# A change to a kernel

A Trainium2 kernel in raw Bass. Each change is traced through the code before it is run; then its result is given, and at the end why.

## The reference

~~~python
import jax, jax.numpy as jnp
from jax import lax
import numpy as np
D_MODEL = 1024
BATCH = 1
SEQ = 512
DEPTH = 2
CHUNK = 128
SGU_GROUPS = 8
SGU_WIDTH = D_MODEL
SGU_GROUP_DIM = SGU_WIDTH // SGU_GROUPS
SB_HEADS = 8
SB_HEAD_DIM = 128
SB_WIDTH = SB_HEADS * SB_HEAD_DIM
Q_BLOCK = 128
D_FF = 4 * D_MODEL
CONV_WIDTH = 3
N_MOD = 6
EPS = 1e-6
IN_COLS = 2 * SGU_WIDTH + 3 * SB_WIDTH + 2 * D_MODEL
kernel_name = "hybrid_sgu_stickbreaking_convffn_trunk"
def _rmsnorm(x, g):
    xf = x.astype(jnp.float32)
    y = xf * lax.rsqrt(jnp.mean(xf * xf, axis=-1, keepdims=True) + EPS)
    return (y * g.astype(jnp.float32)).astype(x.dtype)
def _layernorm(x, g):
    xf = x.astype(jnp.float32)
    mu = jnp.mean(xf, axis=-1, keepdims=True)
    var = jnp.mean(jnp.square(xf - mu), axis=-1, keepdims=True)
    return ((xf - mu) * lax.rsqrt(var + EPS) * g.astype(jnp.float32)).astype(x.dtype)
def _modulate(h, shift, scale):
    return h * (1.0 + scale[:, None, :]) + shift[:, None, :]
def _chunked_sgu(u, v, g_sgu, w_spatial, b_spatial):
    b, s, _ = v.shape
    vn = _layernorm(v, g_sgu)
    vc = vn.reshape(b, s // CHUNK, CHUNK, SGU_GROUPS, SGU_GROUP_DIM)
    causal = jnp.tril(jnp.ones((CHUNK, CHUNK), dtype=bool))
    w_masked = jnp.where(causal[None], w_spatial, 0.0).astype(v.dtype)
    f = jnp.einsum('gts,bcsgd->bctgd', w_masked, vc)
    f = f + jnp.transpose(b_spatial, (1, 0)).astype(v.dtype)[None, None, :, :, None]
    return u * f.reshape(b, s, SGU_WIDTH)
def _stick_breaking_attention(q, k, v):
    b, h, s, dh = q.shape
    nb = s // Q_BLOCK
    scale = SB_HEAD_DIM ** -0.5
    qf = q.astype(jnp.float32) * scale
    kf = k.astype(jnp.float32)
    vf = v.astype(jnp.float32)
    outs = []
    for i in range(nb):
        kv_len = (i + 1) * Q_BLOCK
        qb = qf[:, :, i * Q_BLOCK:kv_len]
        z = jnp.einsum('bhqd,bhkd->bhqk', qb, kf[:, :, :kv_len])
        q_pos = i * Q_BLOCK + jnp.arange(Q_BLOCK)
        mask = jnp.arange(kv_len)[None, :] < q_pos[:, None]
        log_1m_beta = jnp.where(mask, jax.nn.log_sigmoid(-z), 0.0)
        suffix = lax.cumsum(log_1m_beta, axis=3, reverse=True)
        attn = jnp.exp(jnp.where(mask, z + suffix, -jnp.inf))
        outs.append(jnp.einsum('bhqk,bhkd->bhqd', attn, vf[:, :, :kv_len]))
    out = jnp.concatenate(outs, axis=2)
    out = jnp.transpose(out, (0, 2, 1, 3)).reshape(b, s, h * dh)
    return out.astype(v.dtype)
def _token_mixer(h, w_in, g_sgu, w_spatial, b_spatial, w_a_out, w_b_out, w_o):
    b, s, _ = h.shape
    proj = h @ w_in
    split_at = np.cumsum([SGU_WIDTH, SGU_WIDTH, SB_WIDTH, SB_WIDTH, SB_WIDTH, D_MODEL])
    u_a, v_a, q_b, k_b, v_b, gate_a, gate_b = jnp.split(proj, split_at, axis=-1)
    y_a = _chunked_sgu(jax.nn.gelu(u_a, approximate=False), jax.nn.gelu(v_a, approximate=False),
                       g_sgu, w_spatial, b_spatial) @ w_a_out
    to_heads = lambda t: jnp.transpose(t.reshape(b, s, SB_HEADS, SB_HEAD_DIM), (0, 2, 1, 3))
    y_b = _stick_breaking_attention(to_heads(q_b), to_heads(k_b), to_heads(v_b)) @ w_b_out
    merged = jax.nn.sigmoid(gate_a) * y_a + jax.nn.sigmoid(gate_b) * y_b
    return merged @ w_o
def _conv_ffn(h, w_up, conv_w, conv_b, w_down):
    s = h.shape[1]
    up = h @ w_up
    up_p = jnp.pad(up, ((0, 0), (CONV_WIDTH - 1, 0), (0, 0)))
    conv = conv_b[None, None, :]
    for kk in range(CONV_WIDTH):
        conv = conv + conv_w[kk][None, None, :] * up_p[:, kk:kk + s, :]
    a, bval = jnp.split(conv, 2, axis=-1)
    return (jax.nn.gelu(a, approximate=True) * bval) @ w_down
def setup_inputs(seed: int = 0) -> dict:
    key = jax.random.key(seed)
    ks = jax.random.split(key, 20)
    L, D = DEPTH, D_MODEL
    nrm = lambda k, shape, sc: jax.random.normal(k, shape, jnp.float32) * sc
    return {
        "x": nrm(ks[0], (BATCH, SEQ, D), 1.0),
        "c": nrm(ks[1], (BATCH, D), 1.0),
        "w_ada": nrm(ks[2], (L, D, N_MOD * D), 0.1 * D ** -0.5),
        "b_ada": nrm(ks[3], (L, N_MOD * D), 0.05),
        "g_pre_mix": 1.0 + nrm(ks[4], (L, D), 0.05),
        "g_post_mix": 1.0 + nrm(ks[5], (L, D), 0.05),
        "g_pre_ffn": 1.0 + nrm(ks[6], (L, D), 0.05),
        "g_post_ffn": 1.0 + nrm(ks[7], (L, D), 0.05),
        "w_in": nrm(ks[8], (L, D, IN_COLS), D ** -0.5),
        "g_sgu": 1.0 + nrm(ks[9], (L, SGU_WIDTH), 0.05),
        "w_spatial": nrm(ks[10], (L, SGU_GROUPS, CHUNK, CHUNK), CHUNK ** -0.5),
        "b_spatial": 1.0 + nrm(ks[11], (L, SGU_GROUPS, CHUNK), 0.1),
        "w_a_out": nrm(ks[12], (L, SGU_WIDTH, D), SGU_WIDTH ** -0.5),
        "w_b_out": nrm(ks[13], (L, SB_WIDTH, D), SB_WIDTH ** -0.5),
        "w_o": nrm(ks[14], (L, D, D), D ** -0.5),
        "w_up": nrm(ks[15], (L, D, 2 * D_FF), D ** -0.5),
        "conv_w": nrm(ks[16], (L, CONV_WIDTH, 2 * D_FF), CONV_WIDTH ** -0.5),
        "conv_b": nrm(ks[17], (L, 2 * D_FF), 0.02),
        "w_down": nrm(ks[18], (L, D_FF, D), D_FF ** -0.5),
    }
def reference(x, c, w_ada, b_ada, g_pre_mix, g_post_mix, g_pre_ffn, g_post_ffn,
              w_in, g_sgu, w_spatial, b_spatial, w_a_out, w_b_out, w_o,
              w_up, conv_w, conv_b, w_down):
    c_act = jax.nn.silu(c)
    for l in range(DEPTH):
        mod = c_act @ w_ada[l] + b_ada[l]
        shift_m, scale_m, gate_m, shift_f, scale_f, gate_f = jnp.split(mod, N_MOD, axis=-1)
        h = _modulate(_rmsnorm(x, g_pre_mix[l]), shift_m, scale_m)
        y = _token_mixer(h, w_in[l], g_sgu[l], w_spatial[l], b_spatial[l],
                         w_a_out[l], w_b_out[l], w_o[l])
        x = x + (1.0 + gate_m)[:, None, :] * _rmsnorm(y, g_post_mix[l])
        h = _modulate(_rmsnorm(x, g_pre_ffn[l]), shift_f, scale_f)
        y = _conv_ffn(h, w_up[l], conv_w[l], conv_b[l], w_down[l])
        x = x + (1.0 + gate_f)[:, None, :] * _rmsnorm(y, g_post_ffn[l])
    return x
_drawn_inputs = setup_inputs
def setup_inputs(seed=0):
    import zlib
    import numpy as np
    out = dict(_drawn_inputs(seed))
    spreads = {}
    factors = {}
    for name, (base, spread) in spreads.items():
        noise = np.random.default_rng([zlib.crc32(name.encode()), seed]).standard_normal(out[name].shape)
        drawn = base * np.exp(spread * noise) if base else spread * noise
        out[name] = __import__('jax').numpy.asarray(drawn.astype(out[name].dtype))
    for name, factor in factors.items():
        out[name] = (out[name] * factor).astype(out[name].dtype)
    return out
~~~

## The kernel

This version passes the check below. Parts that the changes do not touch are left out, as marked.

~~~python
from contextlib import ExitStack
import concourse.bass as bass
from concourse import mybir
F32 = mybir.dt.float32
F32R = mybir.dt.float32r
BF16 = mybir.dt.bfloat16
ALU = mybir.AluOpType
ACT = mybir.ActivationFunctionType
P = 128
D = 1024
S = 512
DEPTH = 2
KT = D // P
NC = S // P
HEADS = 8
DFF = 4 * D
QUARTERS = 4
PAIRS = DFF // P
SCALE = float(P) ** -0.5
EPS = 1e-6
HALF = S // 2
U_V = 0
U_U = U_V + KT
U_HEAD = U_U + KT
U_GA = U_HEAD + 4 * HEADS
U_GB = U_GA + KT
U_O = U_GB + 2 * KT
U_FFN = U_O + KT
UPQ = PAIRS // QUARTERS
FQ = 2 * UPQ + KT
# ... lines 31 to 36 stand in the diff
        return k, slice(0, S)
    return 4 + k % 4, half(0 if k < 8 else 1)
C_BADA = 0
# ... lines 40 to 44 left out
C_CB = 88
# ... lines 46 to 49 left out
ADA_FIRST = 16
ADA_IN = MODS - ADA_FIRST
ADA_USES = ADA_IN + 1 + ADA_FIRST
def half(hf):
    return slice(hf * HALF, (hf + 1) * HALF)
def n_keys(j):
    return S - P * j
def build(nc, xT, cvec, w_stream, w_ada, cols_d, w_sp, b_sp, outT):
    with ExitStack() as ctx:
        def sb(name, shape, dt=F32):
            return ctx.enter_context(nc.sbuf_tensor(name, shape, dt))
        def sem(name):
            return ctx.enter_context(nc.semaphore(name))
        X = sb("X", [P, KT, S])
        HH, HL = sb("HH", [P, KT, S], F32R), sb("HL", [P, KT, S], F32R)
        AH, AL = sb("AH", [P, KT, S], F32R), sb("AL", [P, KT, S], F32R)
        OH, OL = sb("OH", [P, KT, S], F32R), sb("OL", [P, KT, S], F32R)
        M = sb("M", [P, KT, S])
        raw = sb("raw", [P, RAW, D])
        WH, WL = sb("WH", [P, RING, KT, P], F32R), sb("WL", [P, RING, KT, P], F32R)
        SC = sb("SC", [P, 14 * S], F32R)
        T = sb("T", [P, 5, S])
        ada = sb("ada", [P, D])
        cact = sb("cact", [P, D])
        cols = sb("cols", [P, DEPTH * COLS])
        mod = sb("mod", [P, DEPTH * MODS])
        acc = sb("acc", [P, ADA_FIRST])
        coef = sb("coef", [P, 3, KT])
# ... lines 78 to 84 stand in the diff
        mv = sb("mv", [P, NC, 2])
        rstd = sb("rstd", [P, NC])
        off = {j: sum(n_keys(i) for i in range(j)) for j in range(NC)}
        SPH = {j: SC[:, off[j]:off[j] + n_keys(j)] for j in range(NC)}
        SPL = {j: SC[:, 1280 + off[j]:1280 + off[j] + n_keys(j)] for j in range(NC)}
        ATH = {j: SPH[0] if j == 0 else SC[:, 2560 + off[j] - S:2560 + off[j] - S + n_keys(j)] for j in range(NC)}
# ... lines 91 to 95 left out
        Y_BANKS, X_BANKS = (6, 5), (7, 6)
        GA_BANKS = (0, 1, 2, 4)
        GB_BANKS = (5, 6, 7, 3)
        ps = [ctx.enter_context(nc.psum_tensor(f"ps{i}", [P, S], F32)) for i in range(8)]
        w_landed = [sem(f"w_landed{i}") for i in range(RAW)]
        w_hi, w_split, unit_done = sem("w_hi"), sem("w_split"), sem("unit_done")
        half_done = sem("half_done")
        x_landed, cols_landed, c_landed = sem("x_landed"), sem("cols_landed"), sem("c_landed")
        ada_landed, ada_used, ada_first = sem("ada_landed"), sem("ada_used"), sem("ada_first")
        ada0_landed = [sem(f"ada0_landed{i}") for i in range(3)]
        c_ready = sem("c_ready")
# ... lines 107 to 114 stand in the diff
        q_evac, k_evac, vb_evac, ao_evac = sem("q_evac"), sem("k_evac"), sem("vb_evac"), sem("ao_evac")
        q_split, k_split, vb_tr, vb_split = sem("q_split"), sem("k_split"), sem("vb_tr"), sem("vb_split")
        z_done, ln1p, sp_ready, sfx = sem("z_done"), sem("ln1p"), sem("sp_ready"), sem("sfx")
        arg_masked, attn32, attn_ready = sem("arg_masked"), sem("attn32"), sem("attn_ready")
# ... lines 119 to 127 stand in the diff
        def next_layer(l, size, k):
            return nc.s_assert_within(l * size + k + size, size, DEPTH * size - 1,
                                      skip_runtime_bounds_check_because="only where l + 1 is a layer")
        def col(l, c):
# ... lines 132 to 144 stand in the diff
                for s in range(RAW):
                    sp.wait_ge(w_split, i * RAW + (s + 1))
                    sp.dma_start(raw[:, s], w_stream[bass.ds(i * RAW + (s + RAW), 1)].rearrange("o p n -> (o p) n")
                                 ).then_inc(w_landed[s], 16)
            sp.wait_ge(x_new, (DEPTH * 2 + 1) * 2 * KT)
            sp.dma_start(outT, X[:, :, :]).then_inc(out_landed, 16)
            sp.wait_ge(out_landed, 16)
        @block.gpsimd
        def _(pool):
            nc.gpsimd.memset(ones[:, :], 1.0).then_inc(pool_consts, 1)
# ... lines 155 to 161 stand in the diff
                    pool.wait_ge(w_hi, i * RING + (s + 1))
                    nc.gpsimd.tensor_tensor(WL[:, s].rearrange("p k n -> p (k n)"), raw[:, s % RAW],
                                            WH[:, s].rearrange("p k n -> p (k n)").bitcast(F32),
                                            ALU.subtract).then_inc(w_split, 1)
        @block.scalar
        def _(act):
            def split(l, i, n):
                act.wait_ge(w_landed[n % RAW], (l * (UNITS // RAW) + i * (RING // RAW) + (n // RAW + 1)) * 16)
                act.wait_ge(unit_done, l * UNITS + i * RING + (n + 1))
                nc.scalar.activation(WH[:, n % RING].rearrange("p k n -> p (k n)"), raw[:, n % RAW],
                                     ACT.Copy).then_inc(w_hi, 1)
            def ahead(l, i, base, s):
                split(l, i, base + s + RING)
            def ready(l, i, base, s):
                act.wait_ge(unit_done, l * UNITS + i * 4 + (base + s + 1 + RING))
            def load_ada(l, j):
                act.wait_ge(ada_used, l * ADA_USES + j + 2)
                act.dma_start(ada[:, :], w_ada[bass.ds(l * MODS + (j + ADA_FIRST), 1)].rearrange("o p n -> (o p) n")
                              ).then_inc(ada_landed, 16)
            def square(n, hf, ms):
# ... lines 182 to 215 stand in the diff
                x_root(2 * l, 1)
                shifted(2 * l, 1)
                act.wait_ge(ada_used, l * ADA_USES + 1)
                act.dma_start(ada[:, :], b_sp[bass.ds(l, 1)].to_broadcast([P, D])).then_inc(bsp_landed, 16)
# ... lines 220 to 246 left out
                def head(h, first):
                    base = U_HEAD
# ... lines 249 to 304 left out
                with act.Fori(0, KT // 2) as i:
                    for s in range(4):
                        if s % 2 == 0:
                            ready(l, i, U_GB, s)
                            act.wait_ge(merged, l * KT + i * 2 + (s // 2 + 1))
                            nc.scalar.activation(T[:, s], ps[GB_BANKS[s]][:, :], ACT.Sigmoid).then_inc(gb_sig, 1)
                        ahead(l, i, U_GB, s)
                        load_ada(l, i * 4 + (2 * HEADS + s))
                nc.scalar.preload_act_table(ACT.Sqrt)
                act.wait_ge(merged, l * KT + (KT + 2))
# ... lines 315 to 338 stand in the diff
                def tap(l, q, i, s):
                    tile = q * UPQ + i * 2 + (s // 2 + PAIRS * (s % 2))
                    act.wait_ge(g_ready, (l * QUARTERS + q) * UPQ + i * 2 + (s // 2 + 1))
                    nc.scalar.activation(T[:, s], ps[s][:, :], ACT.Identity, scale=col(l, tile + (C_CW + 4 * PAIRS)),
                                         bias=col(l, tile + C_CB)).then_inc(tap2, 1)
                def quarter(q, last):
                    with act.Fori(0, UPQ // 2) as i:
                        for s in range(4):
# ... lines 347 to 356 left out
                            if s % 2:
                                act.wait_ge(conved, ((l * QUARTERS + q) * UPQ + i * 2) * 2 + (s + 4))
                                nc.scalar.activation(T[:, s - 1], T[:, s - 1], ACT.Gelu_apprx_tanh
                                                     ).then_inc(gelued, 1)
                    if not last:
                        for i in range(KT // 4):
                            for s in range(4):
                                ahead(l, q * (FQ // 4) + (2 * UPQ // 4 + i), U_FFN, s)
# ... lines 365 to 372 stand in the diff
                    quarter(q, False)
# ... lines 374 to 388 stand in the diff
                dve.wait_ge(unit_done, l * UNITS + i * 4 + (base + s + 1 + RING))
            def hi_lo(hi, lo, src, done):
                nc.vector.tensor_copy(hi, src)
                dve.drain()
                return nc.vector.tensor_tensor(lo, src, hi.bitcast(F32), ALU.subtract).then_inc(done, 1)
            def ada_unit(l, j):
                dve.wait_ge(ada_landed, l * MODS * 16 + (j + 1) * 16)
                nc.vector.tensor_tensor_reduce(out=ada[:, :], in0=ada[:, :], in1=cact[:, :], scale=1.0, scalar=0.0,
                                               op0=ALU.mult, op1=ALU.add, accum_out=acc[:, 0:1]).then_inc(ada_used, 1)
                dve.drain()
                nc.vector.tensor_tensor(mod[:, bass.ds(l * MODS + j + ADA_FIRST, 1)], acc[:, 0:1],
                                        col(l, j + (C_BADA + ADA_FIRST)), ALU.add)
                dve.drain()
            def modulation(sh, sc, g):
                nc.vector.tensor_copy(coef[:, 2], mod[:, bass.ds(sh, KT)])
# ... lines 404 to 414 stand in the diff
                    nc.vector.scalar_tensor_tensor(out=HL[:, m, t], in0=M[:, m, t],
# ... lines 416 to 423 stand in the diff
                    if m:
                        low(m - 1)
                low(KT - 1)
                dve.drain()
            def post_coef(l, which):
                gate, g = (GATE_F, C_GPOSTF) if which else (GATE_M, C_GPOSTM)
# ... lines 430 to 437 stand in the diff
                dve.drain()
                for m in ms:
# ... lines 440 to 455 stand in the diff
                                               accum_out=acc[:, k:k + 1]).then_inc(ada_first, 1)
            dve.drain()
# ... lines 458 to 463 stand in the diff
            dve.sem_inc(a_ready, 4)
            dve.sem_inc(q_split, 1)
            dve.sem_inc(k_split, 1)
            dve.sem_inc(o_split, 1)
# ... lines 468 to 488 stand in the diff
                with dve.Fori(0, KT // 4) as i:
                    for s in range(4):
# ... lines 491 to 499 left out
                for c in range(NC):
                    ins = nc.vector.bn_aggr(mv[:, c], stats[:, c])
# ... lines 502 to 509 left out
                for c in range(NC):
                    src = M_tok[:, c].rearrange("p (g d) -> p g d", g=KT)
                    nc.vector.tensor_copy(AH[:, :, c * P:(c + 1) * P], src)
                dve.drain()
                for c in range(NC):
                    src = M_tok[:, c].rearrange("p (g d) -> p g d", g=KT)
# ... lines 516 to 520 left out
                with dve.Fori(0, KT // 4) as i:
                    for s in range(4):
# ... lines 523 to 526 left out
                        bias = ada[:, bass.ds(g * P, P)].unsqueeze(1).to_broadcast([P, NC, P])
# ... lines 528 to 586 left out
                with dve.Fori(0, KT // 2) as i:
                    for s in (1, 3):
# ... lines 589 to 597 left out
                              AL[:, bass.ds(g, 1)].rearrange("p o t -> p (o t)"), T[:, s - 1], merged)
                        ada_unit(l, i * 4 + (2 * HEADS + s - 1))
# ... lines 600 to 628 stand in the diff
                    with dve.Fori(0, UPQ // 2) as i:
                        for s in range(4):
                            tile = q * UPQ + i * 2 + (s // 2 + PAIRS * (s % 2))
                            dve.wait_ge(tap2, ((l * QUARTERS + q) * UPQ + i * 2) * 2 + (s + 1))
# ... lines 633 to 659 left out
                    if not last:
                        for m in range(KT):
                            n = q * (FQ // 4) + (2 * UPQ // 4 + m // 4)
                            ready(l, n, U_FFN, m % 4)
                            nc.vector.tensor_tensor(M[:, m], M[:, m], ps[4 + m % 2][:, :], ALU.add
                                                    ).then_inc(dn_added, 1)
                        dve.drain()
# ... lines 667 to 735 stand in the diff
                    pe.wait_ge(v_gelu, l * KT + i * 4 + (s + 1))
                    pe.wait_ge(v_copied, l * KT + i * 4 + (s + 1))
                    for c in range(NC):
# ... lines 739 to 755 stand in the diff
                def spatial(g):
                    if g >= 2:
                        pe.wait_ge(a_ready, l * KT + g - 1 + 4)
                    for c in range(NC):
                        last = mm3(ps[4 + g % 2][:, c * P:(c + 1) * P], AH[:, g, c * P:(c + 1) * P],
                                   AL[:, g, c * P:(c + 1) * P], WSH[:, g * P:(g + 1) * P],
                                   WSL[:, g * P:(g + 1) * P], True, True)
                    last.then_inc(f_done, 1)
# ... lines 764 to 773 left out
                def suffix(h, js):
                    for j in js:
                        pe.wait_ge(sp_ready, l * 32 + h * 4 + (NC - j))
                        for k in range(j, NC):
                            at = (k - j) * P
                            for part in (SPH[k], SPL[k]):
                                last = nc.tensor.matmul(ps[4 + j][:, at:n_keys(j)],
# ... lines 781 to 783 left out
                def values(h):
                    pe.wait_ge(o_split, l * HEADS + h + 1)
                    pe.wait_ge(vb_split, l * HEADS + h + 1 + 1)
                    for j in (3, 2, 1, 0):
                        pe.wait_ge(attn_ready, l * 32 + h * 4 + (NC - j))
                        out = ps[3][:, j * P:S]
                        vh, vl = VH[:, j * P:(j + 1) * P], VL[:, j * P:(j + 1) * P]
                        nc.tensor.matmul(out, vh, ATH[j], start=j == NC - 1, stop=False, skip_group_check=True)
                        nc.tensor.matmul(out, vh, ATL[j], start=False, stop=False, skip_group_check=True)
                        last = nc.tensor.matmul(out, vl, ATH[j], start=False, stop=j == 0, skip_group_check=True)
                    last.then_inc(av_done, 1)
# ... lines 795 to 800 left out
                def head(h, first):
# ... lines 802 to 823 left out
                    for c in range(NC):
                        last = nc.tensor.transpose(ps[2][:, c * P:(c + 1) * P], T[:, 2, c * P:(c + 1) * P],
# ... lines 826 to 832 left out
                for u in range(KT):
# ... lines 834 to 842 left out
                    if u == 2:
                        values(HEADS - 1)
                pe.wait_ge(o_split, l * HEADS + HEADS + 1)
                pe.sem_inc(pe_stage, 1)
                with pe.Fori(0, KT // 2) as i:
# ... lines 848 to 895 stand in the diff
    from concourse.bass_utils import run_bass_kernel_spmd as run
    a = {k: np.asarray(v) for k, v in inputs.items()}
    L = DEPTH
    def units(w):
# ... lines 900 to 904 left out
    a_out, b_out, w_o, up = flat(a["w_a_out"]), flat(a["w_b_out"]), flat(a["w_o"]), flat(a["w_up"])
    pair = lambda *w: np.stack(w, axis=2).reshape(L, -1, P, KT * P)
    up = pair(up[:, :PAIRS], up[:, PAIRS:])
# ... lines 908 to 933 left out
~~~

## The check

Each version is built for the chip and then run in the instruction-level simulator with its race detector on. The run must end, and the outputs must be finite and agree with the reference within bounds. A version can fail by a data race, a semaphore race, a deadlock, NaN or inf, wrong values, a read of memory that it has not written, or a refusal by the build. The simulator fills memory that was never written with NaN and refuses most reads of bytes that still belong to an earlier tile.

## Change 1, to the kernel above

~~~diff
--- before.py
+++ after.py
@@ -31,6 +31,7 @@
 UNITS = U_FFN + QUARTERS * FQ
 RING = 4
 RAW = 2
+POSTED = {8: (0, 1, 2), 9: (3, 4, 5), 10: (6, 7)}
 DN_ITEMS = (QUARTERS - 1) * KT + 12
 def wo_item(k):
     if k < 4:
@@ -78,7 +79,8 @@
         eps = sb("eps", [P, 1])
         ident = sb("ident", [P, P])
         ones = sb("ones", [P, P])
-        tmp_tri = sb("tmp_tri", [P, P])
+        diag = sb("diag", [P, 2, P])
+        roots = sb("roots", [P, 2, 2])
         ntri, nones = sb("ntri", [P, P], F32R), sb("nones", [P, P], F32R)
         strict, negm = sb("strict", [P, P], BF16), sb("negm", [P, P], BF16)
         stats = sb("stats", [P, NC, 2, 6])
@@ -107,8 +109,10 @@
         bsp_landed, ws_landed = sem("bsp_landed"), sem("ws_landed")
         pool_consts, dve_consts = sem("pool_consts"), sem("dve_consts")
         ws_split = sem("ws_split")
-        xsq, xsum, xroot, xnorm, h_hi, h_ready = (sem(n) for n in ("xsq", "xsum", "xroot", "xnorm", "h_hi", "h_ready"))
-        y_sumsq, y_sum, y_root, x_new = (sem(n) for n in ("y_sumsq", "y_sum", "y_root", "x_new"))
+        xsq, xsum, xroot, x_inv, x_bc = (sem(n) for n in ("xsq", "xsum", "xroot", "x_inv", "x_bc"))
+        xnorm, h_hi, h_ready = sem("xnorm"), sem("h_hi"), sem("h_ready")
+        y_sq, y_acc, y_root, y_inv, y_bc = (sem(n) for n in ("y_sq", "y_acc", "y_root", "y_inv", "y_bc"))
+        x_new = sem("x_new")
         v_gelu, v_tr, v_copied = sem("v_gelu"), sem("v_tr"), sem("v_copied")
         ln_var, ln_root, vn_ready = sem("ln_var"), sem("ln_root"), sem("vn_ready")
         u_gelu, f_done, a_ready = sem("u_gelu"), sem("f_done"), sem("a_ready")
@@ -119,9 +123,9 @@
         av_done, o_split = sem("av_done"), sem("o_split")
         ga_sig, ga_used = sem("ga_sig"), sem("ga_used")
         gb_sig, merged = sem("gb_sig"), sem("merged")
-        wo_sq, wo_evac, wo_acc = sem("wo_sq"), sem("wo_evac"), sem("wo_acc")
+        wo_evac = sem("wo_evac")
         tap2, conved, gelued, g_ready = sem("tap2"), sem("conved"), sem("gelued"), sem("g_ready")
-        dn_added, dn_sq, dn_acc = sem("dn_added"), sem("dn_sq"), sem("dn_acc")
+        dn_added = sem("dn_added")
         out_landed = sem("out_landed")
         act_stage, dve_stage, pe_stage = sem("act_stage"), sem("dve_stage"), sem("pe_stage")
         block = ctx.enter_context(nc.Block())
@@ -132,13 +136,12 @@
             return cols[:, bass.ds(l * COLS + c, 1)]
         @block.sync
         def _(sp):
+            sp.dma_start(X[:, :, :], xT).then_inc(x_landed, 16)
             for k in range(ADA_FIRST):
                 if k >= 3:
                     sp.wait_ge(ada_first, k - 2)
                 sp.dma_start(ADA0[k % 3], w_ada[k]).then_inc(ada0_landed[k % 3], 16)
                 if k == 2:
-                    sp.dma_start(X[:, :, :], xT).then_inc(x_landed, 16)
-                if k == 8:
                     for n in range(RAW):
                         sp.dma_start(raw[:, n], w_stream[n]).then_inc(w_landed[n], 16)
             with sp.Fori(0, (DEPTH * UNITS - RAW) // RAW) as i:
@@ -155,7 +158,7 @@
             pool.wait_ge(pool_consts, 1)
             nc.gpsimd.affine_select(out=ident[:, :], in_=ones[:, :], pattern=[[-1, P]], compare_op=ALU.is_equal,
                                     fill=0.0, base=0, channel_multiplier=1)
-            nc.gpsimd.affine_select(out=tmp_tri[:, :], in_=ones[:, :], pattern=[[-1, P]], compare_op=ALU.is_ge,
+            nc.gpsimd.affine_select(out=diag[:, 0], in_=ones[:, :], pattern=[[-1, P]], compare_op=ALU.is_ge,
                                     fill=0.0, base=0, channel_multiplier=1).then_inc(pool_consts, 1)
             with pool.Fori(0, DEPTH * UNITS // RING) as i:
                 for s in range(RING):
@@ -182,34 +185,34 @@
                 for m in ms:
                     act.wait_ge(x_new, (n * 2 + hf) * KT + (m + 1))
                     nc.scalar.activation(M[:, m, half(hf)], X[:, m, half(hf)], ACT.Square).then_inc(xsq, 1)
-            def root(bank, hf, summed, rooted, count):
-                act.wait_ge(summed, count)
-                b = ps[bank][:, half(hf)]
-                nc.scalar.activation(b, b, ACT.Sqrt, bias=eps[:, 0:1], scale=1.0 / D).then_inc(rooted, 1)
+            def root(bank, hf, which, rooted):
+                nc.scalar.activation(roots[:, which], ps[bank][:, hf * HALF:hf * HALF + 2], ACT.Sqrt,
+                                     bias=eps[:, 0:1], scale=1.0 / D).then_inc(rooted, 1)
             def x_root(n, hf):
-                root(X_BANKS[hf], hf, xsum, xroot, n * 2 + (hf + 1))
+                act.wait_ge(xsum, n * 2 + (hf + 1))
+                root(X_BANKS[hf], hf, 0, xroot)
             def y_root_of(n, hf):
-                root(Y_BANKS[hf], hf, y_sum, y_root, n * 2 + (hf + 1))
-            def shifted(n, hf):
+                act.wait_ge(y_acc, n * 12 + (8 + 4 * hf + 2))
+                root(Y_BANKS[hf], hf, 1, y_root)
+            def shifted(n, hf, between=None):
                 for m in range(KT):
+                    if m == 4 and between:
+                        between()
                     act.wait_ge(xnorm, (n * 2 + hf) * KT + (m + 1))
                     nc.scalar.activation(HH[:, m, half(hf)], M[:, m, half(hf)], ACT.Identity,
                                          bias=coef[:, 2, m:m + 1]).then_inc(h_hi, 1)
-            def begin_layer(l):
-                for n in range(RING):
-                    split(l, 0, n)
-                square(2 * l, 0, range(KT))
-                x_root(2 * l, 0)
-                shifted(2 * l, 0)
             act.sem_inc(wo_evac, 2)
             act.dma_start(cact[:, :], cvec.to_broadcast([P, D])).then_inc(c_landed, 16)
             act.dma_start(cols[:, :], cols_d).then_inc(cols_landed, 16)
             act.wait_ge(c_landed, 16)
             nc.scalar.activation(cact[:, :], cact[:, :], ACT.Silu).then_inc(c_ready, 1)
+            act.wait_ge(x_landed, 16)
             act.wait_ge(dve_consts, 1)
-            act.sem_inc(act_stage, 1)
-            act.wait_ge(ada_first, ADA_FIRST)
-            begin_layer(0)
+            square(0, 0, range(KT))
+            x_root(0, 0)
+            for n in range(RING):
+                split(0, 0, n)
+            shifted(0, 0)
             act.sem_inc(act_stage, 1)
             with act.Fori(0, DEPTH) as l:
                 square(2 * l, 1, range(KT))
@@ -315,24 +318,21 @@
                 def wo_out(k):
                     u, cols_ = wo_item(k)
                     if 4 <= k < 8:
-                        act.wait_ge(half_done, l * 16 + (k + 1))
+                        act.wait_ge(half_done, l * 8 + (k - 4 + 1))
                     else:
                         ready(l, u // 4, U_O, u % 4)
-                    act.wait_ge(wo_acc, l * 12 + (k + 1))
-                    nc.scalar.activation(T[:, k % 2, cols_], ps[k % 2][:, cols_], ACT.Square).then_inc(wo_sq, 1)
+                    act.wait_ge(y_acc, l * 24 + (k + 1))
+                    nc.scalar.activation(T[:, k % 2, cols_], ps[k % 2][:, cols_], ACT.Square).then_inc(y_sq, 1)
                     nc.scalar.activation(M[:, u, cols_], ps[k % 2][:, cols_], ACT.Copy).then_inc(wo_evac, 1)
                     if not 4 <= k < 8:
                         ahead(l, u // 4, U_O, u % 4)
-                for k in range(8):
+                for k in range(12):
                     wo_out(k)
-                y_root_of(2 * l, 0)
-                for k, ms in ((8, (0,)), (9, (1, 2)), (10, (3, 4)), (11, ())):
-                    wo_out(k)
-                    square(2 * l + 1, 0, ms)
-                y_root_of(2 * l, 1)
-                square(2 * l + 1, 0, (5, 6, 7))
+                    if k == 7:
+                        y_root_of(2 * l, 0)
+                    square(2 * l + 1, 0, POSTED.get(k, ()))
                 x_root(2 * l + 1, 0)
-                shifted(2 * l + 1, 0)
+                shifted(2 * l + 1, 0, lambda: y_root_of(2 * l, 1))
                 square(2 * l + 1, 1, range(KT))
                 x_root(2 * l + 1, 1)
                 shifted(2 * l + 1, 1)
@@ -365,8 +365,8 @@
                 def dn_square(k):
                     u, cols_ = wo_item(k)
                     act.wait_ge(dn_added, l * DN_ITEMS + (DN_ITEMS - 12 + k + 1 + 2))
-                    act.wait_ge(dn_acc, l * 12 + (k + 1))
-                    nc.scalar.activation(T[:, k % 2, cols_], M[:, u, cols_], ACT.Square).then_inc(dn_sq, 1)
+                    act.wait_ge(y_acc, l * 24 + 12 + (k + 1))
+                    nc.scalar.activation(T[:, k % 2, cols_], M[:, u, cols_], ACT.Square).then_inc(y_sq, 1)
                 act.wait_ge(g_ready, l * PAIRS + 2)
                 act.sem_inc(act_stage, 1)
                 with act.Fori(0, QUARTERS - 1) as q:
@@ -374,15 +374,22 @@
                 act.wait_ge(g_ready, (l + 1) * PAIRS + 2 - UPQ)
                 quarter(QUARTERS - 1, True)
                 nc.scalar.preload_act_table(ACT.Sqrt)
-                for k in range(12):
+                for k in range(8):
                     dn_square(k)
                     if k < 4:
                         ahead(l, (QUARTERS - 1) * (FQ // 4) + 2 * UPQ // 4, U_FFN, k)
-                    if k == 8:
-                        y_root_of(2 * l + 1, 0)
-                y_root_of(2 * l + 1, 1)
+                y_root_of(2 * l + 1, 0)
                 with act.If(l < DEPTH - 1):
-                    begin_layer(l + 1)
+                    for k in range(8, 12):
+                        dn_square(k)
+                        square(2 * l + 2, 0, POSTED.get(k, ()))
+                        split(l + 1, 0, k - 8)
+                    x_root(2 * l + 2, 0)
+                    shifted(2 * l + 2, 0, lambda: y_root_of(2 * l + 1, 1))
+                with act.Else():
+                    for k in range(8, 12):
+                        dn_square(k)
+                    y_root_of(2 * l + 1, 1)
         @block.vector
         def _(dve):
             def ready(l, i, base, s):
@@ -404,11 +411,18 @@
                 nc.vector.scalar_tensor_tensor(out=coef[:, 0], in0=mod[:, bass.ds(sc, KT)], scalar=1.0,
                                                in1=cols[:, bass.ds(g, KT)], op0=ALU.add, op1=ALU.mult)
                 dve.drain()
-            def reciprocal(bank, hf, rooted, count):
+            def inverse(which, rooted, inverted, count):
                 dve.wait_ge(rooted, count)
-                nc.vector.reciprocal(ps[bank][:, half(hf)], ps[bank][:, half(hf)])
-                dve.drain()
-            def norm(n, hf):
+                nc.vector.reciprocal(roots[:, which], roots[:, which])
+                dve.drain()
+                for c in range(2):
+                    ins = nc.vector.tensor_scalar(diag[:, c], ident[:, :], roots[:, which, c:c + 1], None, ALU.mult)
+                ins.then_inc(inverted, 1)
+            def x_inverse(n, hf):
+                inverse(0, xroot, x_inv, n * 2 + (hf + 1))
+            def y_inverse(n, hf):
+                inverse(1, y_root, y_inv, n * 2 + (hf + 1))
+            def norm(n, hf, between={}):
                 t = half(hf)
                 def low(m):
                     dve.wait_ge(h_hi, (n * 2 + hf) * KT + (m + 1))
@@ -416,8 +430,10 @@
                                                    scalar=coef[:, 2, m:m + 1],
                                                    in1=HH[:, m, t].bitcast(F32), op0=ALU.add, op1=ALU.subtract
                                                    ).then_inc(h_ready, 1)
-                reciprocal(X_BANKS[hf], hf, xroot, n * 2 + (hf + 1))
+                dve.wait_ge(x_bc, n * 2 + (hf + 1))
                 for m in range(KT):
+                    if m in between:
+                        between[m]()
                     nc.vector.scalar_tensor_tensor(out=M[:, m, t], in0=X[:, m, t], scalar=coef[:, 0, m:m + 1],
                                                    in1=ps[X_BANKS[hf]][:, t], op0=ALU.mult, op1=ALU.mult
                                                    ).then_inc(xnorm, 1)
@@ -430,8 +446,9 @@
                 nc.vector.scalar_tensor_tensor(out=coef[:, 1], in0=mod[:, bass.ds(l * MODS + gate, KT)], scalar=1.0,
                                                in1=cols[:, bass.ds(l * COLS + g, KT)], op0=ALU.add, op1=ALU.mult)
                 dve.drain()
-            def post(hf, ms):
+            def post(n, hf, ms):
                 t = half(hf)
+                dve.wait_ge(y_bc, n * 2 + (hf + 1))
                 for m in ms:
                     nc.vector.scalar_tensor_tensor(out=M[:, m, t], in0=M[:, m, t], scalar=coef[:, 1, m:m + 1],
                                                    in1=ps[Y_BANKS[hf]][:, t], op0=ALU.mult, op1=ALU.mult)
@@ -440,16 +457,17 @@
                     nc.vector.tensor_tensor(X[:, m, t], X[:, m, t], M[:, m, t], ALU.add).then_inc(x_new, 1)
             dve.wait_ge(pool_consts, 2)
             nc.vector.memset(eps[:, :], EPS)
-            nc.vector.tensor_scalar(ntri[:, :], tmp_tri[:, :], -1.0, None, ALU.mult)
+            nc.vector.tensor_scalar(ntri[:, :], diag[:, 0], -1.0, None, ALU.mult)
             nc.vector.tensor_scalar(nones[:, :], ones[:, :], -1.0, None, ALU.mult)
-            nc.vector.tensor_scalar(strict[:, :], tmp_tri[:, :], -1.0, 1.0, ALU.mult, ALU.add)
-            nc.vector.tensor_scalar(negm[:, :], tmp_tri[:, :], -1e30, None, ALU.mult).then_inc(dve_consts, 1)
+            nc.vector.tensor_scalar(strict[:, :], diag[:, 0], -1.0, 1.0, ALU.mult, ALU.add)
+            nc.vector.tensor_scalar(negm[:, :], diag[:, 0], -1e30, None, ALU.mult).then_inc(dve_consts, 1)
             dve.drain()
+            dve.sem_inc(x_new, 2 * KT)
             dve.wait_ge(cols_landed, 16)
-            dve.wait_ge(x_landed, 16)
-            dve.sem_inc(x_new, 2 * KT)
             dve.wait_ge(c_ready, 1)
             for k in range(ADA_FIRST):
+                if k == 4:
+                    x_inverse(0, 0)
                 dve.wait_ge(ada0_landed[k % 3], 16 * (k // 3 + 1))
                 nc.vector.tensor_tensor_reduce(out=ADA0[k % 3], in0=ADA0[k % 3], in1=cact[:, :], scale=1.0,
                                                scalar=0.0, op0=ALU.mult, op1=ALU.add,
@@ -458,6 +476,7 @@
             nc.vector.tensor_tensor(mod[:, 0:ADA_FIRST], acc[:, :], cols[:, C_BADA:C_BADA + ADA_FIRST], ALU.add)
             dve.drain()
             modulation(SHIFT_M, SCALE_M, C_GPREM)
+            dve.wait_ge(x_landed, 16)
             norm(0, 0)
             dve.sem_inc(ada_used, 1)
             dve.sem_inc(v_copied, 2)
@@ -468,21 +487,20 @@
             dve.sem_inc(vb_split, 1)
             dve.sem_inc(ga_used, 4)
             dve.sem_inc(merged, 2)
-            dve.sem_inc(wo_acc, 2)
             dve.sem_inc(conved, 4)
             dve.sem_inc(g_ready, 2)
             dve.sem_inc(dn_added, 2)
-            dve.sem_inc(dn_acc, 2)
             with dve.Fori(0, DEPTH) as l:
                 with dve.If(l > 0):
                     for m in range(0, KT, 2):
-                        post(1, (m, m + 1))
+                        post(2 * l - 1, 1, (m, m + 1))
+                x_inverse(2 * l, 1)
                 norm(2 * l, 1)
                 dve.wait_ge(ws_landed, l * 16 + 16)
-                nc.vector.tensor_tensor(tmp_tri[:, :], strict[:, :], ident[:, :], ALU.add)
+                nc.vector.tensor_tensor(diag[:, 0], strict[:, :], ident[:, :], ALU.add)
                 dve.drain()
                 ws = T[:, 3:5].rearrange("p a b -> p (a b)").rearrange("p (g t) -> p g t", g=KT)
-                nc.vector.tensor_tensor(ws, ws, tmp_tri[:, :].unsqueeze(1).to_broadcast([P, KT, P]), ALU.mult)
+                nc.vector.tensor_tensor(ws, ws, diag[:, 0].unsqueeze(1).to_broadcast([P, KT, P]), ALU.mult)
                 dve.drain()
                 hi_lo(WSH, WSL, T[:, 3:5].rearrange("p a b -> p (a b)"), ws_split)
                 dve.drain()
@@ -600,29 +618,16 @@
                         ada_unit(l, i * 4 + (2 * HEADS + s))
                 modulation(l * MODS + SHIFT_F, l * MODS + SCALE_F, l * COLS + C_GPREF)
                 post_coef(l, 0)
-                nc.vector.memset(T[:, 2], 0.0)
-                dve.drain()
-                def add_squares(k, squared, added):
-                    _, cols_ = wo_item(k)
-                    dve.wait_ge(squared, l * 12 + (k + 1))
-                    nc.vector.tensor_tensor(T[:, 2, cols_], T[:, 2, cols_], T[:, k % 2, cols_], ALU.add
-                                            ).then_inc(added, 1)
-                    dve.drain()
-                for k in range(8):
-                    add_squares(k, wo_sq, wo_acc)
-                dve.drain().then_inc(y_sumsq, 1)
-                dve.wait_ge(wo_evac, l * 12 + 8 + 2)
-                reciprocal(Y_BANKS[0], 0, y_root, 4 * l + 1)
-                for k in range(8, 12):
-                    add_squares(k, wo_sq, wo_acc)
-                    if k == 11:
-                        dve.drain().then_inc(y_sumsq, 1)
-                    post(0, (2 * k - 16, 2 * k - 15))
-                dve.wait_ge(wo_evac, l * 12 + 12 + 2)
-                reciprocal(Y_BANKS[1], 1, y_root, 4 * l + 2)
-                norm(2 * l + 1, 0)
+                y_inverse(2 * l, 0)
+                dve.wait_ge(wo_evac, l * 12 + (8 + 2))
+                for ms in POSTED.values():
+                    post(2 * l, 0, ms)
+                x_inverse(2 * l + 1, 0)
+                norm(2 * l + 1, 0, {6: lambda: y_inverse(2 * l, 1)})
+                dve.wait_ge(wo_evac, l * 12 + (12 + 2))
                 for m in range(0, KT, 2):
-                    post(1, (m, m + 1))
+                    post(2 * l, 1, (m, m + 1))
+                x_inverse(2 * l + 1, 1)
                 norm(2 * l + 1, 1)
                 nc.vector.memset(M[:, :, :], 0.0)
                 def quarter(q, last):
@@ -667,69 +672,110 @@
                 def dn_add(k):
                     u, cols_ = wo_item(k)
                     if 4 <= k < 8:
-                        dve.wait_ge(half_done, l * 16 + (k + 9))
+                        dve.wait_ge(half_done, l * 8 + (k + 1))
                     else:
                         ready(l, (QUARTERS - 1) * (FQ // 4) + (2 * UPQ // 4 + u // 4), U_FFN, u % 4)
-                    nc.vector.tensor_tensor(M[:, u, cols_], M[:, u, cols_], ps[4 + k % 2][:, cols_], ALU.add
+                    nc.vector.tensor_tensor(M[:, u, cols_], M[:, u, cols_], ps[k % 2][:, cols_], ALU.add
                                             ).then_inc(dn_added, 1)
                 with dve.Fori(0, QUARTERS - 1) as q:
                     quarter(q, False)
                 quarter(QUARTERS - 1, True)
-                nc.vector.memset(T[:, 2], 0.0)
                 post_coef(l, 1)
                 for k in range(8):
                     dn_add(k)
-                    add_squares(k, dn_sq, dn_acc)
-                dve.drain().then_inc(y_sumsq, 1)
-                for k in range(8, 12):
+                y_inverse(2 * l + 1, 0)
+                for k in range(8, 11):
                     dn_add(k)
-                    if k == 8:
-                        add_squares(k, dn_sq, dn_acc)
-                        reciprocal(Y_BANKS[0], 0, y_root, 4 * l + 3)
-                    post(0, (2 * k - 16, 2 * k - 15))
-                    if k > 8:
-                        add_squares(k, dn_sq, dn_acc)
-                dve.drain().then_inc(y_sumsq, 1)
-                reciprocal(Y_BANKS[1], 1, y_root, 4 * l + 4)
+                    post(2 * l + 1, 0, POSTED[k])
                 with dve.If(l < DEPTH - 1):
                     modulation(next_layer(l, MODS, SHIFT_M), next_layer(l, MODS, SCALE_M),
                                next_layer(l, COLS, C_GPREM))
-                    norm(2 * l + 2, 0)
+                    dn_add(11)
+                    x_inverse(2 * l + 2, 0)
+                    norm(2 * l + 2, 0, {6: lambda: y_inverse(2 * l + 1, 1)})
                 with dve.Else():
+                    dn_add(11)
+                    y_inverse(2 * l + 1, 1)
                     for m in range(0, KT, 2):
-                        post(1, (m, m + 1))
+                        post(2 * l + 1, 1, (m, m + 1))
         @block.tensor
         def _(pe):
             def mm3(out, wh, wl, xh, xl, start, stop):
                 nc.tensor.matmul(out, wh, xh, start=start, stop=False)
                 nc.tensor.matmul(out, wh, xl, start=False, stop=False)
                 return nc.tensor.matmul(out, wl, xh, start=False, stop=stop)
-            def unit(l, i, base, s, bank, src, tiles=None, part=None):
+            def unit(l, i, base, s, bank, src, tiles=None, part=None, between={}):
                 t = slice(0, S) if part is None else half(part)
                 pe.wait_ge(w_split, l * UNITS + i * 4 + (base + s + 1))
                 for k in range(KT):
+                    if k in between:
+                        between[k]()
                     if tiles:
                         pe.wait_ge(tiles[0], tiles[1] + (k + 1))
                     last = mm3(ps[bank][:, t], WH[:, s, k], WL[:, s, k], src[0][:, k, t], src[1][:, k, t],
                                k == 0, k == KT - 1)
                 last.then_inc(half_done if part == 0 else unit_done, 1)
+            def together(l, base, units, n, hf, between={}):
+                t = half(hf)
+                for k in range(KT):
+                    if k in between:
+                        between[k]()
+                    pe.wait_ge(h_ready, (n * 2 + hf) * KT + (k + 1))
+                    for s in units:
+                        if k == 0 and hf == 0:
+                            pe.wait_ge(w_split, l * UNITS + (base + s + 1))
+                        last = mm3(ps[s][:, t], WH[:, s, k], WL[:, s, k], HH[:, k, t], HL[:, k, t],
+                                   k == 0, k == KT - 1)
+                        if k == KT - 1 and hf == 1:
+                            last.then_inc(unit_done, 1)
             H, A, O = (HH, HL), (AH, AL), (OH, OL)
+            def row_sum(bank, hf, sq, start, stop):
+                for c in range(2):
+                    last = nc.tensor.matmul(ps[bank][:, hf * HALF + c:hf * HALF + c + 1],
+                                            sq[:, hf * HALF + c * P:hf * HALF + (c + 1) * P], ones[:, 0:1],
+                                            start=start and c == 0, stop=stop and c == 1, skip_group_check=True)
+                return last
             def x_sum(n, hf, ms):
                 for m in ms:
                     pe.wait_ge(xsq, (n * 2 + hf) * KT + (m + 1))
-                    last = nc.tensor.matmul(ps[X_BANKS[hf]][:, half(hf)], ones[:, :], M[:, m, half(hf)],
-                                            start=m == 0, stop=m == KT - 1)
+                    last = row_sum(X_BANKS[hf], hf, M[:, m], m == 0, m == KT - 1)
                 if m == KT - 1:
                     last.then_inc(xsum, 1)
-            def y_sum_of(n, hf):
-                pe.wait_ge(y_sumsq, n * 2 + (hf + 1))
-                nc.tensor.matmul(ps[Y_BANKS[hf]][:, half(hf)], ones[:, :], T[:, 2, half(hf)], start=True, stop=True
-                                 ).then_inc(y_sum, 1)
+            def y_add(n, k):
+                pe.wait_ge(y_sq, n * 12 + (k + 1))
+                for hf in (0, 1) if k < 4 else (k // 8,):
+                    last = row_sum(Y_BANKS[hf], hf, T[:, k % 2], k == 0, k == 7 + 4 * hf)
+                last.then_inc(y_acc, 1)
+            def broadcast(bank, hf, inverted, done, count):
+                pe.wait_ge(inverted, count)
+                for c in range(2):
+                    last = nc.tensor.matmul(ps[bank][:, hf * HALF + c * P:hf * HALF + (c + 1) * P], ones[:, :],
+                                            diag[:, c], start=True, stop=True)
+                last.then_inc(done, 1)
+            def x_broadcast(n, hf):
+                broadcast(X_BANKS[hf], hf, x_inv, x_bc, n * 2 + (hf + 1))
+            def y_broadcast(n, hf):
+                broadcast(Y_BANKS[hf], hf, y_inv, y_bc, n * 2 + (hf + 1))
+            def last_outputs(n, output):
+                for k in range(12):
+                    between = {}
+                    if k:
+                        between[5] = lambda k=k: y_add(n, k - 1)
+                    output(k, between)
+                    if k == 8:
+                        y_broadcast(n, 0)
+            def begin(l, base, n, before):
+                together(l, base, range(4), n, 0, before)
+                x_sum(n, 1, range(KT))
+                x_broadcast(n, 1)
+                together(l, base, (0, 1), n, 1)
             pe.sem_inc(unit_done, RING)
             pe.sem_inc(v_tr, 4)
             pe.sem_inc(vb_tr, 1)
+            pe.sem_inc(y_acc, 2)
             pe.wait_ge(dve_consts, 1)
             x_sum(0, 0, range(KT))
+            x_broadcast(0, 0)
             pe.sem_inc(pe_stage, 1)
             with pe.Fori(0, DEPTH) as l:
                 def v_transpose(i, s):
@@ -739,17 +785,20 @@
                         last = nc.tensor.transpose(ps[4 + s % 2][:, c * P:(c + 1) * P], T[:, s, c * P:(c + 1) * P],
                                                    ident[:, :])
                     last.then_inc(v_tr, 1)
-                def first_half(base, n):
-                    for s in range(4):
-                        unit(l, 0, base, s, s, H, None if s else (h_ready, n * 2 * KT), 0)
-                    x_sum(n, 1, range(KT))
-                first_half(U_V, 2 * l)
+                pe.wait_ge(dn_added, l * DN_ITEMS + 2)
+                def add_before():
+                    with pe.If(l > 0):
+                        y_add(2 * l - 1, 11)
+                def broadcast_before():
+                    with pe.If(l > 0):
+                        y_broadcast(2 * l - 1, 1)
+                begin(l, U_V, 2 * l, {2: add_before, 5: broadcast_before})
                 for i in range(KT // 4):
                     for s in range(4):
                         if i:
                             unit(l, i, U_V, s, s, H)
-                        else:
-                            unit(l, i, U_V, s, s, H, None if s else (h_ready, (4 * l + 1) * KT), 1)
+                        elif s > 1:
+                            unit(l, i, U_V, s, s, H, None, 1)
                         if s:
                             v_transpose(i, s - 1)
                     v_transpose(i, 3)
@@ -848,48 +897,48 @@
                     for s in range(4):
                         pe.wait_ge(merged, l * KT + i * 2 + (s // 2 + 1))
                         unit(l, i, U_GB, s, GB_BANKS[s], O if s % 2 else H)
-                for k in range(12):
+                def wo_out(k, between):
                     u, _ = wo_item(k)
                     pe.wait_ge(wo_evac, l * 12 + (k + 1))
                     unit(l, u // 4, U_O, u % 4, k % 2, A, None if k else (merged, l * KT + 2),
-                         None if k < 4 else k // 8)
-                    if k == 8:
-                        y_sum_of(2 * l, 0)
-                x_sum(2 * l + 1, 0, range(5))
-                y_sum_of(2 * l, 1)
-                x_sum(2 * l + 1, 0, (5, 6, 7))
-                def up(q, i, part=None):
-                    for s in range(4):
+                         None if k < 4 else k // 8, between)
+                last_outputs(2 * l, wo_out)
+                x_sum(2 * l + 1, 0, range(KT))
+                x_broadcast(2 * l + 1, 0)
+                def up(q, i, units=range(4), part=None):
+                    for s in units:
                         pe.wait_ge(conved, ((l * QUARTERS + q) * UPQ + i * 2) * 2 + (s + 1))
-                        unit(l, q * (FQ // 4) + i, U_FFN, s, s, H,
-                             None if s or part is None else (h_ready, ((2 * l + 1) * 2 + part) * KT), part)
-                def down(q, k, added, part=None):
+                        unit(l, q * (FQ // 4) + i, U_FFN, s, s, H, None, part)
+                def down(q, k, added, bank, part=None, between={}):
                     u = k if part is None else 4 + k % 4
                     pe.wait_ge(dn_added, l * DN_ITEMS + added + (k + 1))
-                    unit(l, q * (FQ // 4) + (2 * UPQ // 4 + u // 4), U_FFN, u % 4, 4 + k % 2, O,
-                         None if k else (g_ready, (l * QUARTERS + q) * UPQ + 2), part)
-                up(0, 0, 0)
-                x_sum(2 * l + 1, 1, range(KT))
-                up(0, 0, 1)
+                    unit(l, q * (FQ // 4) + (2 * UPQ // 4 + u // 4), U_FFN, u % 4, bank, O,
+                         None if k else (g_ready, (l * QUARTERS + q) * UPQ + 2), part, between)
+                pe.wait_ge(wo_evac, l * 12 + (12 + 2))
+                pe.wait_ge(conved, l * PAIRS * 2 + 4)
+                begin(l, U_FFN, 2 * l + 1, {2: lambda: y_add(2 * l, 11), 5: lambda: y_broadcast(2 * l, 1)})
+                up(0, 0, (2, 3), 1)
                 pe.sem_inc(pe_stage, 1)
                 with pe.Fori(1, UPQ // 2) as i:
                     up(0, i)
                 for k in range(KT):
-                    down(0, k, 0)
+                    down(0, k, 0, 4 + k % 2)
                 with pe.Fori(1, QUARTERS - 1) as q:
                     with pe.Fori(0, UPQ // 2) as i:
                         up(q, i)
                     for k in range(KT):
-                        down(q, k, q * KT)
+                        down(q, k, q * KT, 4 + k % 2)
                 with pe.Fori(0, UPQ // 2) as i:
                     up(QUARTERS - 1, i)
-                for k in range(12):
-                    down(QUARTERS - 1, k, (QUARTERS - 1) * KT, None if k < 4 else k // 8)
-                    if k == 8:
-                        y_sum_of(2 * l + 1, 0)
-                y_sum_of(2 * l + 1, 1)
+                pe.wait_ge(conved, (l + 1) * PAIRS * 2 + (4 - 2))
+                last_outputs(2 * l + 1, lambda k, between: down(QUARTERS - 1, k, (QUARTERS - 1) * KT, k % 2,
+                                                                None if k < 4 else k // 8, between))
                 with pe.If(l < DEPTH - 1):
                     x_sum(2 * l + 2, 0, range(KT))
+                    x_broadcast(2 * l + 2, 0)
+                with pe.Else():
+                    y_add(2 * l + 1, 11)
+                    y_broadcast(2 * l + 1, 1)
 def kernel(**inputs):
     import numpy as np
     import concourse.bacc as bacc
~~~

### Trace

Step 1. Hunks in order.
- `POSTED` groups the eight m for k = 8, 9, 10.
- `tmp_tri` becomes `diag` [P,2,P], and `roots` [P,2,2] is new.
- `x_inv`, `x_bc`, `y_sq`, `y_acc`, `y_inv` and `y_bc` replace the sumsq semaphores.
- Sync loads X first and `raw` at k == 2.
- Scalar: `root` reads two PSUM columns; `begin_layer` and the `ada_first` wait go.
- Vector: `inverse` builds diagonals; `norm` and `post` wait on broadcasts; `dn_add` reads banks 0 and 1.
- Tensor: `together`, `row_sum`, `broadcast`, `last_outputs` and `begin` are new; part-0 units are fewer.

Step 2. Space. Eight [P,8,512] buffers take 131072 bytes, `raw` 8192, WH and WL 32768, SC 28672, T 10240, `ada` and `cact` 8192: 219136. `cols` at about 344 columns per layer adds 2752, and the small tensors, with `diag` 1024 and `roots` 16, about 4388. The total is near 226276 of 229376 bytes. Growth is 528 bytes, and the allocation printed before it already exceeded the 208 KiB figure, so that carveout is not being applied to this kernel. It fits.

Step 3. Mathematics of the new reduction. `row_sum` uses `sq[:, ...]` as the stationary operand and `ones[:, 0:1]` as moving, so out[token] = sum over partitions, in fp32. `broadcast` computes ones.T @ diag, so column j holds inv[j] on every partition. Does `start=start and c == 0` leave column 1 accumulating on stale data? The Trainium skill's PSUM page says first_mm clears the bits of the whole 2 KiB bank over the written quadrants; column 1 then finds its bit clear and overwrites. Later flags-0 matmuls add in both columns.

Step 4. Can another start in the same bank break an open sum? Y half 0 is bank 6, Y half 1 bank 5, X half 0 bank 7, X half 1 bank 6. While bank 5 stays open for k = 8..11, the tensor engine starts groups in bank 6 (`y_broadcast(n, 0)`), bank 7 (`x_sum`, `x_broadcast`) and banks 0 to 3. None is bank 5. The `x_sum(n, 1)` start in bank 6 comes after `y_broadcast(n, 0)`, and its `xsq` comes from squares behind `post(2l, 1, ...)`, hence after the vector engine finished reading bank 6 for half 0. That also closes a bank conflict there.

Step 5. `y_acc` counts. Initial 2. `wo_out(0)` needs l*24+1; k = 2 needs 3, meaning add 0 is done, so T[:,0] is free. k = 11 needs 12, ten adds, add 9 being the last reader of T[:,1]. `dn_square(0)` at l = 0 needs 13, eleven adds, add 10 the last on T[:,0]. `y_root_of(0, 0)` needs 10, eight adds. At n = 1, half 1 needs 26, all 24 adds. Every value fits.

Step 6. `half_done`. Part 0 is now only k = 4..7 in each of two stages: 8 per layer. Scalar waits l*8+1..4; `dn_add(4)` waits l*8+5. Correct. `unit_done` in `begin`: units 0 and 1 increment in `together(..., hf=1)` at k = 7, in order, then units 2 and 3 through `unit(..., 1)`. Correct.

Step 7. Does the interleaving deadlock in `begin(l, U_FFN, ...)`? Tensor at k = 2 does `y_add(2l, 11)`, having needed `h_ready` for k = 0, 1. Those are `low(0)` and `low(1)`, needing shifted m = 0, 1, before the scalar engine's `m == 4` callback. That callback's `y_root_of` waits for this add, then continues with m = 4. The vector engine runs `low(4)` at m = 5, then at m = 6 `y_inverse` waits for the root. Tensor at k = 5 waits `y_inv`, having needed only `h_ready` 5, which is `low(4)`. The chain moves. Between layers it is the same, with `begin` inside the next iteration.

Step 8. `last_outputs` for the FFN. Add 7 is inside output 8; the scalar root follows dn_square 7; the vector `y_inverse` follows dn_add 7; `y_broadcast` follows output 8; then dn_add 8 and `post`. Output 9's add 8 needs dn_square 8, which is first in the scalar If branch. `square(..., POSTED[8])` needs `post`, which is available. `split(l + 1, 0, 0)` waits for unit UNITS-4, completed by output 8. Output 11 needs 10 dn adds; dn_add 11 follows on vector. In the last layer the Else branches issue add 11, root, inverse, broadcast and post. `x_new` ends at 16+64 = 80, the value sync awaits.

Step 9. Banks 0 to 3 reuse. `conved` starts at 4 with 64 per layer. The wait (l+1)*64+2 means 62 items, so s = 0, 1 of the last trip are consumed before `down` uses banks 0 and 1. Next, `begin` for the FFN waits l*64+4 and all `wo_evac`; the next layer waits `dn_added` l*36+2, meaning all 36. For banks 2 and 3, the `g_ready` tile waits imply the last pairs are consumed. Bank 5 for `y_add(…, 0)`: `down` k = 1 waits 26 of `dn_added`, all 24 adds out of banks 4 and 5.

Step 10. Overwrites of `diag` and `roots`. Each `inverse` is followed by a `norm` or `post` waiting on the matching broadcast before the next `inverse`; `y_inverse` at m = 6 comes after `x_bc` was awaited. The triangle write to `diag[:, 0]` follows `norm(2*l, 1)`. Scalar's next write of `roots[:, 0]` is behind `xsum`, which tensor raises after `h_ready` of the previous half; `roots[:, 1]` likewise lies behind the broadcast on the tensor queue. No open pair remains.

Step 11. Start-up. The `x_new` credit comes before X lands, but scalar waits `x_landed` itself and vector does so before `norm(0, 0)`. `x_inverse(0, 0)` at k == 4 waits on scalar's `x_root`, placed before the `split` calls, so sync, still needing `ada_first`, is not in a cycle. Does removing `act.wait_ge(ada_first, ADA_FIRST)` let squares or splits overwrite ADA0? Where ADA0 lives is in left-out lines; the printed lines do not show an overlap with M, WH or WL. Undecided, and not counted as a fault.

Step 12. Weighing. No printed line yields a fault. The riskiest new accesses are the open bank 5 sum, closed by the bank separation in Step 4, and the mid-`norm` inverse, closed by the `m == 4` and `m == 6` ordering in Step 7. The ADA0 placement is the residual risk, a data race if it exists. The forecast is a pass.

Verdict before the run: it passes the check (chance of passing: 77 in 100).

### Result

The version passed the check.

## Why change 1 passed

A near version gave wrong values:

~~~text
output 0 (1, 512, 1024): relative error 6.310e-02 (under 2e-2 is asked for); farthest at (0, 50, 668): -5.593465805053711 for -4.625788688659668
~~~

From that version to this one:

~~~diff
--- before.py
+++ after.py
@@ -734,5 +734,5 @@
                     last = nc.tensor.matmul(ps[bank][:, hf * HALF + c:hf * HALF + c + 1],
                                             sq[:, hf * HALF + c * P:hf * HALF + (c + 1) * P], ones[:, 0:1],
-                                            start=start, stop=stop, skip_group_check=True)
+                                            start=start and c == 0, stop=stop and c == 1, skip_group_check=True)
                 return last
             def x_sum(n, hf, ms):
~~~

The weak point is `row_sum`. It builds two one-column sums side by side in one PSUM bank and the same partitions, and each is accumulated over eight tiles.

The deciding rule is the Trainium skill's PSUM page: a start matmul clears the written-bits of the whole 2 KiB bank over the quadrants it writes, and a later matmul without start overwrites where the bit is clear. With `start=start and c == 0` only the first column starts. Column 1 then finds its bit clear and overwrites, and from the second tile on both columns add.

In the near version `start=start` let column 1's start clear column 0's bit. The second tile then overwrote column 0, so tile 0 of eight was lost for the first 128 tokens of each half. Column 1 stayed whole.

`root` reads those two columns, so the affected inverse roots come out too large, by roughly sqrt(8/7), about 1.07, if the tiles carry equal energy. The message fits: the farthest element is token 50, inside column 0 of half 0, and its value is too large in magnitude. The relative error is 6.310e-02, and nothing is NaN. The mapping to that one element is likely, since no run isolates it. The `stop` edit has no effect on data by the same page.

On a chip. No chip run of this version is shown, and a pass in the simulator leaves that open.

The trace in hindsight. Step 3 decided it: it asked about `start=start and c == 0` and closed it with the whole-bank clear, the mechanism the near version shows.

Step 4 is false in "While bank 5 stays open for k = 8..11": `for hf in (0, 1) if k < 4` opens bank 5 at k = 0, so it is open for k = 0..11. Its conclusion stands, because no other start falls in bank 5 in that span.

Step 2's "about 344 columns per layer" and step 11's ADA0 placement rested on left-out lines. The pass does not confirm either detail, but it settles what hung on them for the simulator: the kernel fits, and no race on ADA0 was reported.

To carry over. When a change keeps several accumulating sums open at once in the same PSUM bank and quadrants, check that only the first matmul issued there carries start; another start clears its neighbours' written-bits, and their next matmul without start then overwrites the partial sums they hold.
